# A change to a kernel

A Trainium2 kernel in raw Bass. Each change is traced through the code before it is run; then its result is given, and at the end why.

## The inputs

From the reference program:

~~~python
D_MODEL = 1024
BATCH = 1
SEQ = 1024
DEPTH = 1
DEC_BATCH = 8
DEC_SEQ = 16
PAST_LEN = 256
CHUNK = 64
HEAD_DIM = 64
ATTN_SCALE = HEAD_DIM ** -0.5
NEG_INF = -1e30
EPS = 1e-6
A_HEADS = 8
A_WIDTH = A_HEADS * HEAD_DIM
A_BACK_CHUNKS = 8
A_PAST = A_BACK_CHUNKS * CHUNK
A_BAND = (A_BACK_CHUNKS + 1) * CHUNK
REL_CLIP = 256
REL_SIZE = (CHUNK - 1) + REL_CLIP + 1
B_HEADS = 8
B_KV_HEADS = 2
B_GROUP = B_HEADS // B_KV_HEADS
B_WIDTH = B_HEADS * HEAD_DIM
B_KV_WIDTH = B_KV_HEADS * HEAD_DIM
B_WINDOW = 128
B_BACK_CHUNKS = B_WINDOW // CHUNK
B_PAST = B_BACK_CHUNKS * CHUNK
B_BAND = (B_BACK_CHUNKS + 1) * CHUNK
MIX_WIDTH = A_WIDTH + B_WIDTH
IN_WIDTH = 3 * A_WIDTH + B_WIDTH + 2 * B_KV_WIDTH
PEER_HEADS = 8
N_KEYS = 128
N_EXPERTS = N_KEYS * N_KEYS
PEER_TOPK = 16
D_KEY = 256
D_HALF = D_KEY // 2
PEER_BLOCK = 128
kernel_name = "hymba_chunk_band_swa_peer_stream_step"
_drawn_inputs = setup_inputs
def setup_inputs(seed: int = 0) -> dict:
    key = jax.random.key(seed)
    ks = jax.random.split(key, 20)
    f32 = jnp.float32
    la = min(A_PAST, PAST_LEN)
    lb = min(B_WINDOW, PAST_LEN)
    def nrm(k, shape, scale):
        return jax.random.normal(k, shape, f32) * scale
    return {
        "x_prompt": nrm(ks[0], (BATCH, SEQ, D_MODEL), 1.0),
        "x_sample": nrm(ks[1], (DEC_BATCH, DEC_SEQ, D_MODEL), 1.0),
        "cache_a_k": nrm(ks[2], (DEPTH, DEC_BATCH, la, A_HEADS, HEAD_DIM), 1.0),
        "cache_a_v": nrm(ks[3], (DEPTH, DEC_BATCH, la, A_HEADS, HEAD_DIM), 1.0),
        "cache_b_k": nrm(ks[4], (DEPTH, DEC_BATCH, lb, B_KV_HEADS, HEAD_DIM), 1.0),
        "cache_b_v": nrm(ks[5], (DEPTH, DEC_BATCH, lb, B_KV_HEADS, HEAD_DIM), 1.0),
        "norm1_g": 1.0 + nrm(ks[6], (DEPTH, D_MODEL), 0.02),
        "w_in": nrm(ks[7], (DEPTH, D_MODEL, IN_WIDTH), D_MODEL ** -0.5),
        "rel_bias": nrm(ks[8], (DEPTH, A_HEADS, REL_SIZE), 0.1),
        "sinks": nrm(ks[9], (DEPTH, B_HEADS), 0.5),
        "out_norm_a_g": 1.0 + nrm(ks[10], (DEPTH, A_WIDTH), 0.02),
        "out_norm_b_g": 1.0 + nrm(ks[11], (DEPTH, B_WIDTH), 0.02),
        "w_out": nrm(ks[12], (DEPTH, MIX_WIDTH, D_MODEL), MIX_WIDTH ** -0.5),
        "norm2_g": 1.0 + nrm(ks[13], (DEPTH, D_MODEL), 0.02),
        "w_query": nrm(ks[14], (DEPTH, D_MODEL, PEER_HEADS * D_KEY), D_MODEL ** -0.5),
        "sub_keys": nrm(ks[15], (DEPTH, PEER_HEADS, 2, N_KEYS, D_HALF), D_HALF ** -0.5),
        "expert_u": nrm(ks[16], (DEPTH, N_EXPERTS, D_MODEL), D_MODEL ** -0.5),
        "expert_v": nrm(ks[17], (DEPTH, N_EXPERTS, D_MODEL), PEER_HEADS ** -0.5),
        "norm_f_g": 1.0 + nrm(ks[18], (D_MODEL,), 0.02),
    }
def setup_inputs(seed=0):
    import zlib
    import numpy as np
    out = dict(_drawn_inputs(seed))
    spreads = {}
    factors = {'out_norm_a_g': 9.629, 'out_norm_b_g': 9.61, 'norm2_g': 8.95, 'norm_f_g': 8.414}
    for name, (base, spread) in spreads.items():
        noise = np.random.default_rng([zlib.crc32(name.encode()), seed]).standard_normal(out[name].shape)
        drawn = base * np.exp(spread * noise) if base else spread * noise
        out[name] = __import__('jax').numpy.asarray(drawn.astype(out[name].dtype))
    for name, factor in factors.items():
        out[name] = (out[name] * factor).astype(out[name].dtype)
    return out
~~~

## The kernel

This version passes the check below. Parts that the changes do not touch are left out, as marked.

~~~python
import concourse.bass as bass
from concourse import mybir
from concourse.alu_op_type import AluOpType as ALU
from contextlib import ExitStack
F32 = mybir.dt.float32
U32 = mybir.dt.uint32
BF16 = mybir.dt.bfloat16
ACT = mybir.ActivationFunctionType
AX_X = mybir.AxisListType.X
P = 128
D = 1024
KD = D // P
HD = 64
H = 8
AW = H * HD
NT_PROMPT = 8
NT = 9
# ... lines 18 to 26 left out
SCALE = HD ** -0.5
NEG = -1e30
LOWEST = -3.0e38
NKEYS = 128
TOPK = 16
# ... lines 32 to 38 stand in the diff
PE_ORDER = [("x2T",)] + [s for k in range(4) for s in [("q", k, l) for l in range(4)] + [("keys", k)]] + [("turn",)]
PE_AT = {5: [("x2T",)], 23: [("turn",)], 14: [("keys", 3)]}
for k in range(4):
    PE_AT.setdefault(6 + 2 * k, [])
    if k:
        PE_AT[6 + 2 * k] += [("keys", k - 1)]
    PE_AT[6 + 2 * k] += [("q", k, 0), ("q", k, 1)]
    PE_AT[7 + 2 * k] = [("q", k, 2), ("q", k, 3)]
# ... lines 47 to 58 stand in the diff
TILE_PARTS = item_parts(15)
class Chain:
    def __init__(self, eng, sem):
        self.eng, self.sem, self.n = eng, sem, 0
    def restart(self):
        self.settle()
        self.eng.sem_clear(self.sem)
        self.n = 0
    def mark(self, ins):
        ins.then_inc(self.sem, 1)
        self.n += 1
    def pass_on(self):
        self.eng.sem_inc(self.sem, 1)
        self.n += 1
        self.settle()
    def settle(self):
        self.eng.wait_ge(self.sem, self.n)
def invert_rms(dve, ch, r, squares, tmp, width):
    v, q = tmp[:, 0, :], tmp[:, 1, :]
    ch.mark(dve.tensor_scalar(v, squares, 1.0 / width, EPS, ALU.mult, ALU.add))
    ch.mark(dve.reciprocal(r, r))
    ch.settle()
    ch.mark(dve.tensor_tensor(q, r, r, ALU.mult))
    ch.settle()
    ch.mark(dve.tensor_tensor(q, q, v, ALU.mult))
    ch.settle()
    ch.mark(dve.tensor_scalar(q, q, -0.5, 1.5, ALU.mult, ALU.add))
    ch.settle()
    ch.mark(dve.tensor_tensor(r, r, q, ALU.mult))
    ch.settle()
def build(nc, ins, outs):
    (x_prompt, x_sample, ckT, cv, ckbT, cvb, g1, w_in, bias_a, bias_b, bias_sa, bias_sb, sinks, sink_rows,
     g_ab, w_out, g2, w_query, subk, experts, gf) = ins
    (y_p, y_s, ak_p, av_p, bk_p, bv_p, ak_s, av_s, bk_s, bv_s) = outs
    h_dram = nc.dram_tensor("h_scratch", (NT * P, D), F32, kind="Internal").ap()
    ctx = ExitStack()
    with ctx:
        def sem(name):
            return ctx.enter_context(nc.semaphore(name))
        PS = ctx.enter_context(nc.psum_tensor("PS", [P, 8, 512], F32))
# ... lines 99 to 101 left out
        arena_t = ctx.enter_context(nc.sbuf_tensor("arena", [P, ARENA], F32))
# ... lines 103 to 105 left out
        def carve(*shape):
            n = 1
            for s in shape:
                n *= s
            v = arena_t[:, top[0]:top[0] + n]
            top[0] += n
            assert top[0] <= ARENA, top[0]
            if len(shape) == 2:
                v = v.rearrange("p (a b) -> p a b", a=shape[0])
            return v
# ... lines 116 to 119 left out
        w_out_sb = carve(KD, D)
        overlay = top[0]
        bias_a_sb = carve(H, A_KEYS)
        bias_b_sb = carve(H, B_KEYS)
# ... lines 124 to 141 left out
        x_sb = [carve(D) for _ in range(2)]
        xn = carve(D)
        xT = carve(KD, P)
        o_sb = carve(D)
# ... lines 146 to 152 left out
        sink_sb = carve(H + 1)
# ... lines 154 to 160 left out
        sd = carve(H)
        es = carve(H)
# ... lines 163 to 234 left out
        def gcol(g, n):
            return g.unsqueeze(2).broadcast_to([P, n, P])
        with nc.Block() as block:
            @block.sync
            def _(sp):
# ... lines 240 to 247 left out
                sp.dma_start(sink_sb[:, 0:H], sinks[0:1, :].broadcast_to([P, H])).then_inc(const_in, 16)
                sp.dma_start(sink_sb[:, H:H + 1], sink_rows).then_inc(const_in, 16)
# ... lines 250 to 258 left out
                with sp.Fori(0, 2) as i:
                    for p in range(2):
                        sp.sem_inc(z_free, 1)
# ... lines 262 to 264 left out
                for t in range(4, NT_PROMPT):
# ... lines 266 to 270 left out
                    if t == NT_PROMPT - 1:
                        sp.dma_start(bk_p, z[:, KB]).then_inc(kv_stored, 16)
                        sp.dma_start(bv_p, z[:, VB]).then_inc(kv_stored, 16)
                    sp.wait_ge(kv_stored, 32 * (t - 3) + (32 if t == NT_PROMPT - 1 else 0))
                    sp.sem_inc(z_free, 1)
                    if t == NT_PROMPT - 1:
                        break
                    store_h(t, p)
                    if t + 2 < NT_PROMPT:
                        sp.dma_start(x_sb[p], x_prompt[(t + 2) * P:(t + 3) * P, :]).then_inc(x_in[p], 16)
                    elif t + 2 == NT_PROMPT:
                        sp.dma_start(x_sb[p], x_sample).then_inc(x_in[p], 16)
                t = NT_PROMPT
# ... lines 284 to 300 left out
                sp.wait_ge(nm_ready, 16 * NT_PROMPT)
# ... lines 302 to 310 left out
                store_h(NT_PROMPT - 1, 1)
# ... lines 312 to 320 left out
            def _(pool):
                for ahead in (z_free, o_psum, h_ready, dpT_ready, doT_ready, ds_psum, sso_ready, shifted):
                    pool.sem_inc(ahead, CREDIT)
                ch = Chain(pool, pool_chain)
                ch.mark(pool.memset(ident, 0.0))
                ch.settle()
# ... lines 327 to 332 left out
                for w in (k2, v2, kb_win, vb2):
                    ch.mark(pool.memset(w, 0.0))
                ch.mark(pool.memset(valid, NEG))
                ch.settle()
                def shift(t):
                    pool.wait_ge(o_psum, 16 * t + CREDIT)
                    ch.pass_on()
                    for blk in range(A_BLK - 1):
                        a, b = blk * P, (blk + 1) * P
                        ch.mark(pool.tensor_copy(k_win[:, :, a:b], k_win[:, :, a + P:b + P]))
                        ch.mark(pool.tensor_copy(v_win[:, blk, :], v_win[:, blk + 1, :]))
                        ch.mark(pool.tensor_copy(valid[:, a:b], valid[:, a + P:b + P]))
                        if blk == 0:
                            ch.mark(pool.tensor_copy(kb_win[:, 0:P], kb_win[:, P:2 * P]))
                            ch.mark(pool.tensor_copy(vb_win[:, 0, :], vb_win[:, 1, :]))
                        ch.settle()
                    ch.mark(pool.memset(valid[:, A_KEYS - P:A_KEYS], 0.0))
                    pool.wait_ge(z_ready, 5 * t + 5)
                    ch.pass_on()
                    ch.mark(pool.tensor_copy(v_win[:, A_BLK - 1, :], z[:, VA]))
# ... lines 353 to 364 left out
                pool.wait_ge(nm_ready, 16 * NT_PROMPT)
# ... lines 366 to 369 left out
            def _(act):
                def norm(t, u, p):
                    act.wait_ge(x_in[p], 16 * u + 16)
                    act.activation(xn, x_sb[p], ACT.Square, accum_out=ss[:, 0:1]).then_inc(ss_ready, 1)
# ... lines 374 to 398 left out
                def out_squares(t):
                    act.wait_ge(o_ready, 2 * t + 2)
                    act.activation(sc[0][:, 0:AW], o_sb[:, 0:AW], ACT.Square,
                                   accum_out=ss[:, 1:2]).then_inc(sso_ready, 1)
                    act.activation(sc[1][:, 0:AW], o_sb[:, AW:D], ACT.Square,
                                   accum_out=ss[:, 2:3]).then_inc(sso_ready, 1)
# ... lines 405 to 424 left out
                with act.Fori(0, NT_PROMPT // 2) as i:
                    for p in range(2):
                        t = 2 * i + p
                        for n in range(16):
                            w = A_KEYS if n < H else B_KEYS
                            act.wait_ge(nm_ready, 16 * t + n + 1)
                            act.activation(sc[n % 2][:, 0:w], sc[n % 2][:, 0:w], ACT.Exp, bias=nm[:, n:n + 1],
                                           accum_out=den[:, n:n + 1]).then_inc(e_ready, 1)
# ... lines 433 to 445 left out
                def stream(b, p):
                    s = sc[p]
                    act.wait_ge(dnm_ready, 3 * b + 1)
                    act.activation(s[:, 0:CA + FR], s[:, 0:CA + FR], ACT.Exp, bias=nm_s[p][:, 0:1],
                                   accum_out=den_s[p][:, 0:1]).then_inc(de_ready, 1)
                    act.wait_ge(dnm_ready, 3 * b + 3)
                    sb = s[:, CA + FR:CA + FR + CB + FR]
                    act.activation(sb, sb, ACT.Exp, bias=nm_s[p][:, 1:2],
                                   accum_out=den_s[p][:, 1:2]).then_inc(de_ready, 1)
# ... lines 455 to 465 left out
            def _(dve):
                ch = Chain(dve, dve_chain)
                def norm(t, p):
                    dve.wait_ge(rms_ready, t + 1)
                    invert_rms(dve, ch, rstd[:, 0:1], ss[:, 0:1], newton[:, :, 0:1], D)
                    dve.tensor_scalar(xn, x_sb[p], rstd[:, 0:1], None, ALU.mult).then_inc(xn_ready, 1)
                def piece(t, k):
                    if k < 2:
                        dve.wait_ge(xT_psum, 2 * t + k + 1)
                        dve.tensor_tensor(xT[:, 4 * k:4 * k + 4, :], PS[:, UNIT, :].rearrange("p (b c) -> p b c", c=P),
                                          gcol(g1_sb[:, 4 * k:4 * k + 4], 4), ALU.mult).then_inc(xT_ready, 1)
                def merge(t, p):
                    dve.wait_ge(rmso_ready, t + 1)
                    invert_rms(dve, ch, rstd[:, 1:3], ss[:, 1:3], newton, AW)
                    dve.tensor_scalar(o_sb[:, 0:AW], o_sb[:, 0:AW], rstd[:, 1:2], None, ALU.mult).then_inc(on_ready, 1)
                    dve.tensor_scalar(o_sb[:, AW:D], o_sb[:, AW:D], rstd[:, 2:3], None, ALU.mult).then_inc(on_ready, 1)
                    dve.wait_ge(oT_psum, t + 1)
                    dve.tensor_tensor(oT, PS[:, 4:6, :].rearrange("p a (b c) -> p (a b) c", c=P), gcol(g_ab_sb, KD),
                                      ALU.mult).then_inc(oT_ready, 1)
                    for c in range(2):
                        dve.wait_ge(wo_psum, 2 * t + c + 1)
                        cols = slice(512 * c, 512 * c + 512)
                        dve.tensor_tensor(x_sb[p][:, cols], PS[:, 6 + c, :], x_sb[p][:, cols],
                                          ALU.add).then_inc(h_ready, 1)
                def item(t, n):
                    q = n % 2
                    h = n % H
# ... lines 493 to 497 left out
                    if n < H:
                        dve.tensor_copy(sc[q][:, 4 * P:A_KEYS], PS[:, S_OWN, 0:P]).then_inc(s_read, 1)
                        dve.tensor_tensor(sc[q][:, 0:4 * P], PS[:, S_BANK[q], :], valid[:, 0:4 * P], ALU.add)\
                           .then_inc(s_read, 1)
                        s, bias, floor = sc[q], bias_a_sb[:, h, :], LOWEST
                    else:
                        s, bias, floor = sc[q][:, 0:B_KEYS], bias_b_sb[:, h, :], sink_sb[:, h:h + 1]
                        dve.tensor_tensor(s, PS[:, S_BANK[q], 0:B_KEYS], valid[:, A_KEYS - B_KEYS:A_KEYS],
                                          ALU.add).then_inc(s_read, 1)
                    dve.wait_ge(s_read, TILE_PARTS * t + item_parts(n))
                    ch.pass_on()
                    ch.mark(dve.tensor_tensor_reduce(s, s, bias, 1.0, floor, ALU.add, ALU.max, m_sb[:, n:n + 1]))
                    ch.settle()
                    dve.tensor_scalar(nm[:, n:n + 1], m_sb[:, n:n + 1], -1.0, None, ALU.mult)\
                       .then_inc(nm_ready, 1)
                dve.wait_ge(g1_in, 16)
                norm(0, 0)
# ... lines 515 to 519 left out
                with dve.Fori(0, NT_PROMPT // 2) as i:
                    for p in range(2):
                        t = 2 * i + p
                        dve.wait_ge(shifted, t + 1 + CREDIT)
                        for n in range(16):
                            item(t, n)
                            if n == NORM_AT:
                                norm(t + 1, 1 - p)
# ... lines 528 to 530 left out
                        dve.tensor_tensor(sd, nm[:, H:16], sink_sb[:, 0:H], ALU.add).then_inc(sd_ready, 1)
                        dve.wait_ge(es_ready, t + 1)
                        ch.mark(dve.tensor_tensor(den[:, H:16], den[:, H:16], es, ALU.add))
                        ch.settle()
                        ch.mark(dve.reciprocal(rcp, den))
                        ch.settle()
                        dve.wait_ge(o_psum, 16 * t + 16 + CREDIT)
                        for g, bank in enumerate((OA_BANK, OB_BANK)):
                            dve.tensor_tensor(
                                o_sb[:, AW * g:AW * (g + 1)].rearrange("p (h d) -> p h d", h=H),
                                PS[:, bank, :].rearrange("p (h d) -> p h d", h=H),
                                rcp[:, H * g:H * (g + 1)].unsqueeze(2).broadcast_to([P, H, HD]), ALU.mult)\
# ... lines 543 to 553 left out
                def collect(b):
                    fr = bass.ds(b * FR, FR)
                    dve.wait_ge(doT_psum, b + 1)
                    oa = PS[:, 6, :].rearrange("p (j c) -> p j c", j=4)
                    ob = PS[:, 7, 0:P].rearrange("p (n g f) -> p n g f", n=2, g=4)
                    dve.tensor_copy(xT[0:64, 0:4, fr], oa[0:64, :, 0:FR]).then_inc(doT_ready, 1)
                    dve.tensor_copy(xT[64:P, 0:4, fr], oa[64:P, :, FR:2 * FR]).then_inc(doT_ready, 1)
                    dve.tensor_copy(xT[0:64, 4:8, fr], ob[0:64, 0]).then_inc(doT_ready, 1)
                    dve.tensor_copy(xT[64:P, 4:8, fr], ob[64:P, 1]).then_inc(doT_ready, 1)
                def stream(b, p, first=False, last=False):
                    cols = (slice(0, CA + FR), slice(CA + FR, CA + FR + CB + FR))
                    for g, (bias, floor) in enumerate(((bias_sa_sb, LOWEST), (bias_sb_sb, sink_sb[:, H:H + 1]))):
                        dve.wait_ge(ds_psum, 2 * b + g + 1 + CREDIT)
                        ch.pass_on()
                        keys = cols[g].stop - cols[g].start
                        ch.mark(dve.tensor_tensor_reduce(sc[p][:, cols[g]], PS[:, 2 * g + p, 0:keys], bias,
                                                         1.0, floor, ALU.add, ALU.max, m_s[p][:, g:g + 1]))
                        ch.settle()
                        dve.tensor_scalar(nm_s[p][:, g:g + 1], m_s[p][:, g:g + 1], -1.0, None, ALU.mult)\
                           .then_inc(dnm_ready, 1)
                    dve.wait_ge(dnm_ready, 3 * b + 2)
                    dve.tensor_tensor(sd_s[p], nm_s[p][:, 1:2], sink_sb[:, H:H + 1], ALU.add)\
# ... lines 576 to 578 left out
                    if not first:
                        collect(b - 1)
                    dve.wait_ge(de_ready, 3 * b + 3)
                    ch.mark(dve.tensor_tensor(den_s[p][:, 1:2], den_s[p][:, 1:2], es_s[p], ALU.add))
                    ch.settle()
                    ch.mark(dve.reciprocal(rcp_s[p], den_s[p]))
                    ch.settle()
                    for g in range(2):
                        dve.tensor_scalar(sc[p][:, cols[g]], sc[p][:, cols[g]], rcp_s[p][:, g:g + 1], None,
                                          ALU.mult).then_inc(dp_ready, 1)
                    ch.restart()
                dve.wait_ge(qkT_ready, 4 * NT_PROMPT + 4)
# ... lines 591 to 599 left out
                collect(7)
                dve.wait_ge(do_psum, 1)
                dve.tensor_copy(o_sb[:, 0:AW], PS[:, 0, :]).then_inc(o_ready, 1)
                dve.tensor_copy(o_sb[:, AW:D].rearrange("p (n g d) -> p g n d", n=2, g=4),
                                PS[:, 1, :].rearrange("p (g n d) -> p g n d", n=2, g=4)).then_inc(o_ready, 1)
                merge(NT_PROMPT, 0)
            @block.tensor
            def _(pe):
# ... lines 608 to 636 left out
                def scores(t, n):
# ... lines 638 to 640 left out
                    if n < H:
# ... lines 642 to 648 left out
                    else:
                        kv, g = (n - H) // 4, (n - H) % 4
# ... lines 651 to 654 left out
                def turn(t, n):
# ... lines 656 to 659 left out
                    for k in range(A_BLK if n < H else 2):
# ... lines 661 to 664 left out
                def weigh(t, n):
                    pe.wait_ge(pT_ready, TILE_PARTS * t + item_parts(n))
                    if n < H:
                        cols = slice(n * HD, min(n + 2, H) * HD)
                        for k in range(A_BLK):
                            mm = pe.matmul(PS[:, OA_BANK, cols], pT[n % 2][:, k, :],
                                           v_win[:, k, cols], start=(k == 0), stop=(k == A_BLK - 1))
                    else:
                        h = n - H
                        kv = h // 4
                        for k in range(2):
                            mm = pe.matmul(PS[:, OB_BANK, h * HD:(h + 1) * HD], pT[n % 2][:, k, :],
                                           vb_win[:, k, kv * HD:(kv + 1) * HD], start=(k == 0), stop=(k == 1))
                    mm.then_inc(o_psum, 1)
# ... lines 679 to 695 left out
                with pe.Fori(0, NT_PROMPT) as t:
# ... lines 697 to 701 left out
                    for n in range(16):
# ... lines 703 to 705 left out
                        if n:
                            weigh(t, n - 1)
                        if n in PIECE_AT:
                            piece(t + 1, PIECE_AT[n])
                    weigh(t, 15)
# ... lines 711 to 748 left out
                pe.wait_ge(qkT_ready, 4 * NT_PROMPT + 4)
                stream_scores(0, 0, 0)
                pe.wait_ge(h_ready, 2 * NT_PROMPT + CREDIT)
# ... lines 752 to 763 left out
                out_project(NT_PROMPT, NT_PROMPT)
        top[0] = shared_top
        uv = [carve(2 * D) for _ in range(RING)]
        x3 = [carve(2 * D).bitcast(BF16).rearrange("p (g c) -> p g c", g=4) for _ in range(2)]
        x2 = carve(D)
        hb = [carve(D) for _ in range(2)]
# ... lines 770 to 788 stand in the diff
        fi = carve(H, TOPK)
        eidx = carve(SLOTS)
        gate = carve(SLOTS)
        expert_T = [carve(SLOTS).bitcast(U32) for _ in range(2)]
        gate_T = [carve(SLOTS) for _ in range(2)]
        gden = carve(H)
# ... lines 795 to 798 left out
        ss2 = carve(2)
        rstd2 = carve(2)
        newton2 = carve(2, 1)
        ACC, Q_BANK, K_BANK = 0, 6, 7
# ... lines 803 to 812 left out
        split_ready = sem("split_ready")
        x3_in = [sem(f"x3_in{p}") for p in range(2)]
# ... lines 815 to 818 left out
        key_psum = sem("key_psum")
        key_ready = sem("key_ready")
        halves_done = sem("halves_done")
        g_shift = sem("g_shift")
        g_exp = sem("g_exp")
        eidx_ready = sem("eidx_ready")
# ... lines 825 to 828 left out
        uv_in = [sem(f"uv_in{s}") for s in range(RING)]
# ... lines 830 to 835 left out
        ssf_ready = sem("ssf_ready")
        rmsf_ready = sem("rmsf_ready")
        y_ready = sem("y_ready")
        y_stored = sem("y_stored")
# ... lines 840 to 842 left out
        with nc.Block() as block:
            @block.sync
            def _(sp):
                sp.dma_start(hb[0], h_dram[0:P, :]).then_inc(h_in[0], 16)
                sp.dma_start(g2_bc, g2[0:1, :].broadcast_to([P, D])).then_inc(bc_in, 16)
                sp.dma_start(gf_bc, gf[0:1, :].broadcast_to([P, D])).then_inc(bc_in, 16)
                sp.dma_start(hb[1], h_dram[P:2 * P, :]).then_inc(h_in[1], 16)
                def spread(t):
                    sp.wait_ge(split_ready, 3 * t + 3)
                    if t >= 2:
                        sp.wait_ge(xb_ready, SLOTS * (t - 1))
                    for c in range(3):
                        for g in range(4):
                            sp.dma_start(x3[t % 2][32 * c:32 * c + 32, g, :], parts3[c][32 * g:32 * g + 32, :])\
# ... lines 857 to 871 stand in the diff
                sp.wait_ge(y_stored, 16 * NT)
            @block.gpsimd
            def _(pool):
                ch = Chain(pool, pool_b)
                pool.iota(rank, pattern=[[1, CAND]], base=0, channel_multiplier=0,
                          allow_small_or_imprecise_dtypes=True).then_inc(rank_ready, 1)
                pool.wait_ge(rank_ready, 1)
                ch.mark(pool.memset(pick, 0.0))
                ch.settle()
# ... lines 881 to 890 left out
                for t in range(NT):
                    pool.wait_ge(routed, t + 1)
                    for o in range(SLOTS):
                        n = t * SLOTS + o
                        tok = 32 * (o % 4) + o // 4
                        r = n % RING
                        if n >= RING and (n - RING) % 4 == 0:
                            pool.wait_ge(four_used, (n - RING) // 4 + 1)
                        pool.indirect_dma_start(
                            out=uv[r], out_offset=None, in_=experts,
# ... lines 901 to 903 left out
            def _(act):
                def route(t, step, k=0):
                    p = t % 2
                    if step == "norm":
                        act.wait_ge(h_in[p], 16 * (t // 2) + 16)
                        act.activation(x2, hb[p], ACT.Square, accum_out=ss2[:, 0:1]).then_inc(ss2_ready, 1)
                        act.wait_ge(ss2_ready, t + 1)
                        act.activation(rstd2[:, 0:1], ss2[:, 0:1], ACT.Sqrt, bias=eps, scale=1.0 / D)\
                           .then_inc(rms2_ready, 1)
                    if step == "x2T":
                        act.wait_ge(x2T_psum, t + 1)
                        act.copy(x2T.rearrange("p a b -> p (a b)"),
                                 PS[:, Q_BANK:K_BANK + 1, :].rearrange("p a b -> p (a b)")).then_inc(x2T_ready, 1)
                    if step == "q":
                        act.wait_ge(q_psum, 4 * t + k + 1)
# ... lines 919 to 924 stand in the diff
                        act.copy(s_sb[:, at:at + 4, :].rearrange("p a b -> p (a b)"), PS[:, K_BANK, :])\
                           .then_inc(key_ready, 1)
                    if step == "gates":
                        act.wait_ge(g_shift, t + 1)
                        act.activation(gate, gate, ACT.Exp).then_inc(g_exp, 1)
                    if step == "turned":
                        act.wait_ge(turn_psum, 2 * t + 2)
# ... lines 932 to 938 stand in the diff
                for step, *k in ACT_ORDER:
                    route(0, step, *k)
                for t in range(NT):
                    for f in range(FOURS):
                        if t + 1 < NT:
                            for step, *k in ACT_AT.get(f, ()):
                                route(t + 1, step, *k)
                        if t and f == SQUARES_AT:
                            squares(t - 1)
                        n = t * FOURS + f
                        act.wait_ge(dots_ready, 4 * n + 4)
                        act.activation(a_gelu[n % 2], a_dot[n % 2], ACT.Gelu).then_inc(gelu_ready, 1)
                squares(NT - 1)
            @block.vector
            def _(dve):
                ch = Chain(dve, chain_b)
                def dot(t, o):
                    n = t * SLOTS + o
                    r = n % RING
                    dve.wait_ge(xb_ready, n + 1)
                    dve.wait_ge(uv_in[r], 16 * (n // RING + 1))
                    dve.tensor_tensor_reduce(uv[r][:, 0:D], uv[r][:, 0:D], xb(n), 1.0, 0.0, ALU.mult, ALU.add,
                                             a_dot[(n // 4) % 2][:, n % 4:n % 4 + 1]).then_inc(dots_ready, 1)
                def weight(n):
                    t, f = n // FOURS, n % FOURS
                    dve.wait_ge(gelu_ready, n + 1)
                    if n >= 2:
                        dve.wait_ge(four_used, n - 1)
                    if f == 0:
                        dve.wait_ge(gate_T_ready, t + 1)
                    dve.tensor_tensor(wz[n % 2][:, :, 31], a_gelu[n % 2],
                                      gate_T[t % 2].rearrange("p (g j) -> p g j", g=4)[:, :, f], ALU.mult)\
                       .then_inc(wgt_ready, 1)
                def top16(values, left, src, idx):
                    ch.mark(dve.max(values[:, 0:8], src))
                    ch.settle()
                    ch.mark(dve.match_replace(left, values[:, 0:8], src, LOWEST))
                    ch.mark(dve.max_index(idx[:, 0:8], values[:, 0:8], src))
                    ch.settle()
# ... lines 978 to 984 stand in the diff
                        dve.wait_ge(rms2_ready, t + 1)
                        invert_rms(dve, ch, rstd2[:, 0:1], ss2[:, 0:1], newton2, D)
# ... lines 987 to 1012 stand in the diff
                        sv4 = sv.rearrange("p (h two) k -> p h two k", two=2)
                        ch.mark(dve.tensor_scalar(si4[:, hs, 0, :], si4[:, hs, 0, :], float(NKEYS), None, ALU.mult))
                        ch.settle()
                        at = 0
                        for i, w in enumerate(ROWS):
# ... lines 1018 to 1020 left out
                            for dst, v4 in ((cand, sv4), (expert_of, si4)):
                                if w == 1:
                                    a = v4[:, hs, 0, i:i + m]
                                    b = v4[:, hs, 1, 0:1].broadcast_to([P, QSP, m])
                                else:
                                    a = v4[:, hs, 0, i:i + 1].broadcast_to([P, QSP, w])
                                    b = v4[:, hs, 1, 0:w]
                                ch.mark(dve.tensor_tensor(dst[:, hs, at:at + w * m], a, b, ALU.add))
# ... lines 1029 to 1055 stand in the diff
                    if step == "gates":
                        g3 = gate.rearrange("p (h k) -> p h k", h=H)
                        dve.wait_ge(g_exp, t + 1)
                        ch.mark(dve.tensor_reduce(gden, g3, AX_X, ALU.add))
                        ch.settle()
                        ch.mark(dve.reciprocal(gden, gden))
                        ch.settle()
                        dve.tensor_tensor(g3, g3, gden.unsqueeze(2).broadcast_to([P, H, TOPK]), ALU.mult)\
                           .then_inc(gate_ready, 1)
                        ch.restart()
                    if step == "turned":
                        dve.wait_ge(turn_psum, 2 * t + 1)
# ... lines 1068 to 1082 stand in the diff
                dve.wait_ge(zeros_ready, 2)
                for step, *k in DVE_ORDER:
                    route(0, step, *k)
# ... lines 1086 to 1104 stand in the diff
            def _(pe):
                def spread_x(n):
                    t, o = n // SLOTS, n % SLOTS
                    if t >= NT:
                        return
                    if o == 0:
                        pe.wait_ge(x3_in[t % 2], 16 * 12 * (t // 2 + 1))
                    if n >= 2:
                        pe.wait_ge(dots_ready, n - 1)
                    g, j = o % 4, o // 4
                    for c in range(2):
                        mm = pe.matmul(PS[:, 2 + 2 * (n % 2) + c, :], pick[0:96, j:j + 1].broadcast_to([96, P]),
                                       x3[t % 2][0:96, g, 512 * c:512 * c + 512], start=True, stop=True)
                    mm.then_inc(xb_ready, 1)
                def weigh(n, c):
                    t, f = n // FOURS, n % FOURS
                    if c == 0:
                        pe.wait_ge(wgt_ready, n + 1)
                        if f == 0 and t:
                            pe.wait_ge(acc_free, t)
                    for g in range(4):
                        r = (4 * n + g) % RING
                        mm = pe.matmul(PS[32 * g:32 * g + 32, ACC + c, :], wz[n % 2][:, g, 31 - f:63 - f],
                                       uv[r][:, D + 512 * c:D + 512 * c + 512], start=(f == 0), stop=(f == FOURS - 1))
                    if c == 1:
                        mm.then_inc(four_used, 1)
                def route(t, step, k=0, l=0):
                    if step == "x2T":
                        pe.wait_ge(x2_ready, t + 1)
                        if t:
                            pe.wait_ge(routed, t)
                            pe.wait_ge(gate_T_ready, t)
                        for j in range(KD):
                            mm = pe.transpose(PS[:, Q_BANK + j // 4, (j % 4) * P:(j % 4 + 1) * P],
                                              x2[:, j * P:(j + 1) * P], ident)
                        mm.then_inc(x2T_psum, 1)
                    if step == "q":
                        if l == 0 and k == 0:
                            pe.wait_ge(x2T_ready, t + 1)
                        if l == 0 and k:
                            pe.wait_ge(q_ready, 4 * t + k)
                        c = (4 * k + l) * P
                        for j in range(KD):
                            mm = pe.matmul(PS[:, Q_BANK, l * P:(l + 1) * P], w_query_sb[:, j, c:c + P], x2T[:, j, :],
                                           start=(j == 0), stop=(j == KD - 1))
                        if l == 3:
                            mm.then_inc(q_psum, 1)
                    if step == "keys":
                        pe.wait_ge(q_ready, 4 * t + k + 1)
                        if k:
                            pe.wait_ge(key_ready, 4 * t + k)
                        for l in range(4):
                            mm = pe.matmul(PS[:, K_BANK, l * P:(l + 1) * P], qT2[:, l, :], subk_sb[:, 4 * k + l, :],
# ... lines 1158 to 1164 stand in the diff
                pe.wait_ge(w_query_ready, 16 * (KD + 1))
                for step, *k in PE_ORDER:
                    route(0, step, *k)
                pe.wait_ge(pick_ready, 3)
                spread_x(0)
                spread_x(1)
                for t in range(NT):
                    for f in range(FOURS):
# ... lines 1173 to 1193 stand in the diff
    import concourse.bacc as bacc
    from concourse import mybir as mb
    from concourse.bass_utils import run_bass_kernel_spmd as run
    rel = np.asarray(rel_bias)[0]
# ... lines 1198 to 1212 left out
    arrays = {
# ... lines 1214 to 1225 left out
        "w_out": np.asarray(w_out)[0],
        "g2": np.asarray(norm2_g),
        "w_query": np.asarray(w_query)[0],
        "subk": np.asarray(sub_keys)[0].transpose(3, 0, 1, 2).reshape(128, 2048),
# ... lines 1230 to 1236 stand in the diff
        sent[f"in_{name}"] = a
        ins.append(nc.dram_tensor(f"in_{name}", a.shape, mb.dt.from_np(a.dtype), kind="ExternalInput").ap())
    shapes = [(1024, 1024), (128, 1024), (512, 512), (512, 512), (128, 128), (128, 128),
              (128, 512), (128, 512), (128, 128), (128, 128)]
# ... lines 1241 to 1246 left out
~~~

## The check

Each version is built for the chip and then run in the instruction-level simulator with its race detector on. The run must end, and the outputs must be finite and agree with the reference within bounds. A version can fail by a data race, a semaphore race, a deadlock, NaN or inf, wrong values, a read of memory that it has not written, or a refusal by the build. The simulator fills memory that was never written with NaN and refuses most reads of bytes that still belong to an earlier tile.

## Change 1, to the kernel above

~~~diff
--- before.py
+++ after.py
@@ -32,7 +32,7 @@
 ROWS = [TOPK // (i + 1) for i in range(TOPK)]
 CAND = sum(ROWS)
 SLOTS = H * TOPK
-RING = 8
+RING = 10
 QSP = 2
 FOURS = SLOTS // 4
 COLLECT_AT, SQUARES_AT, FINISH_AT = 1, 2, 3
@@ -47,12 +47,14 @@
 ACT_AT = {4: [("norm",)], 6: [("x2T",)], 8: [("q", 0)], 9: [("keys", 0)], 10: [("q", 1)], 11: [("keys", 1)],
           12: [("q", 2)], 13: [("keys", 2)], 14: [("q", 3)], 15: [("keys", 3)], 22: [("gates",)], 24: [("turned",)]}
 ACT_ORDER = [s for f in sorted(ACT_AT) for s in ACT_AT[f]]
-DVE_AT = {4: [("norm",)], 6: [("split",)], 9: [("halves", 0)], 10: [("sums", 0)], 11: [("halves", 1)],
-          12: [("experts", 0)], 13: [("halves", 2)], 14: [("sums", 1)], 15: [("halves", 3)], 16: [("experts", 1)],
-          17: [("sums", 2)], 18: [("experts", 2)], 19: [("sums", 3)], 20: [("experts", 3)], 21: [("shift",)],
-          22: [("gates",)], 24: [("turned",)]}
+DVE_AT = {4: [("norm",)], 6: [("split",)], 21: [("shift",)], 22: [("gates",)], 24: [("turned",)]}
+for k in range(4):
+    pieces = [("halves", k, l) for l in range(4)] + [("sums", k), ("best", k, 0), ("best", k, 1)]
+    pieces += [("experts", k, 0), ("experts", k, 1)]
+    for i in range(3):
+        DVE_AT[9 + 3 * k + i] = pieces[3 * i:3 * i + 3]
 DVE_ORDER = [s for f in sorted(DVE_AT) for s in DVE_AT[f]]
-ARENA = 53000
+ARENA = 56000
 CREDIT = 1
 def item_parts(n):
     return 2 * (n + 1) if n < H else 2 * H + n - H + 1
@@ -770,19 +772,19 @@
         x2T = carve(KD, P)
         qT2 = carve(2 * QSP, P)
         s_sb = carve(8, P)
+        s_flat = s_sb.rearrange("p a b -> p (a b)")
         s_left = carve(P)
         g2_bc = carve(D)
         gf_bc = carve(D)
-        y_sb = carve(D)
         rank = carve(CAND)
-        onehot_w = carve(QSP * TOPK * CAND)
-        onehot = onehot_w.rearrange("p (a b) -> p a b", b=CAND)
-        parts3 = [onehot_w[:, 512 * c:512 * c + 512].bitcast(BF16) for c in range(3)]
+        shared = carve(TOPK * CAND + 2 * H * CAND)
+        onehot = shared[:, 0:TOPK * CAND].rearrange("p (a b) -> p a b", b=CAND)
+        cand = shared[:, TOPK * CAND:(TOPK + H) * CAND].rearrange("p (a b) -> p a b", b=CAND)
+        expert_of = shared[:, (TOPK + H) * CAND:].rearrange("p (a b) -> p a b", b=CAND)
+        parts3 = [shared[:, 512 * c:512 * c + 512].bitcast(BF16) for c in range(3)]
         sv = carve(16, TOPK)
         si_u = carve(16, TOPK).bitcast(U32)
         si = carve(16, TOPK)
-        cand = carve(H, CAND)
-        expert_of = carve(H, CAND)
         c_left = carve(CAND)
         fv = carve(H, TOPK)
         fi_u = carve(H, TOPK).bitcast(U32)
@@ -857,15 +859,15 @@
                               .then_inc(x3_in[t % 2], 16)
                 def store(t):
                     sp.wait_ge(y_ready, t + 1)
-                    sp.dma_start(y_p[t * P:(t + 1) * P, :] if t < NT_PROMPT else y_s, y_sb).then_inc(y_stored, 16)
+                    sp.dma_start(y_p[t * P:(t + 1) * P, :] if t < NT_PROMPT else y_s, hb[t % 2]).then_inc(y_stored, 16)
                 spread(0)
                 for t in range(NT):
                     if t >= 1:
+                        store(t - 1)
                         if t + 1 < NT:
-                            sp.wait_ge(ssf_ready, t)
+                            sp.wait_ge(y_stored, 16 * t)
                             sp.dma_start(hb[(t + 1) % 2], h_dram[(t + 1) * P:(t + 2) * P, :])\
                               .then_inc(h_in[(t + 1) % 2], 16)
-                        store(t - 1)
                     if t + 1 < NT:
                         spread(t + 1)
                 store(NT - 1)
@@ -919,6 +921,8 @@
                         act.copy(qT2.rearrange("p a b -> p (a b)"), PS[:, Q_BANK, :]).then_inc(q_ready, 1)
                     if step == "keys":
                         act.wait_ge(key_psum, 4 * t + k + 1)
+                        if k == 0:
+                            act.wait_ge(split_ready, 3 * t + 3)
                         if 4 * t + k >= 2:
                             act.wait_ge(halves_done, 4 * t + k - 1)
                         at = 4 * (k % 2)
@@ -932,7 +936,8 @@
                         act.copy(gate_T[p], PS[:, K_BANK, 0:P]).then_inc(gate_T_ready, 1)
                 def squares(t):
                     act.wait_ge(acc_free, t + 1)
-                    act.activation(hb[t % 2], y_sb, ACT.Square, accum_out=ss2[:, 1:2]).then_inc(ssf_ready, 1)
+                    act.wait_ge(halves_done, 4 * min(t + 2, NT))
+                    act.activation(s_flat, hb[t % 2], ACT.Square, accum_out=ss2[:, 1:2]).then_inc(ssf_ready, 1)
                     act.wait_ge(ssf_ready, t + 1)
                     act.activation(rstd2[:, 1:2], ss2[:, 1:2], ACT.Sqrt, bias=eps, scale=1.0 / D)\
                        .then_inc(rmsf_ready, 1)
@@ -978,7 +983,7 @@
                     ch.mark(dve.max(values[:, 8:16], left))
                     ch.settle()
                     ch.mark(dve.max_index(idx[:, 8:16], values[:, 8:16], left))
-                def route(t, step, k=0):
+                def route(t, step, k=0, h=0):
                     p = t % 2
                     hs = slice(QSP * k, QSP * (k + 1))
                     if step == "norm":
@@ -987,26 +992,29 @@
                         dve.scalar_tensor_tensor(out=x2, in0=hb[p], scalar=rstd2[:, 0:1], in1=g2_bc,
                                                  op0=ALU.mult, op1=ALU.mult).then_inc(x2_ready, 1)
                     if step == "split":
-                        left = y_sb
+                        left = s_flat
                         dve.wait_ge(x2_ready, t + 1)
                         dve.tensor_copy(parts3[0], x2).then_inc(split_ready, 1)
                         dve.wait_ge(split_ready, 3 * t + 1)
                         if t >= 2:
-                            dve.wait_ge(y_stored, 16 * (t - 1))
+                            dve.wait_ge(ssf_ready, t - 1)
                         ch.mark(dve.tensor_tensor(left, x2, parts3[0], ALU.subtract))
                         ch.settle()
                         dve.tensor_copy(parts3[1], left).then_inc(split_ready, 1)
                         dve.wait_ge(split_ready, 3 * t + 2)
                         dve.tensor_tensor(parts3[2], left, parts3[1], ALU.subtract).then_inc(split_ready, 1)
                     if step == "halves":
-                        dve.wait_ge(key_ready, 4 * t + k + 1)
-                        ch.pass_on()
-                        for j in range(4):
-                            l = 4 * k + j
-                            top16(sv[:, l, :], s_left, s_sb[:, 4 * (k % 2) + j, :], si_u[:, l, :])
-                        ch.settle()
-                        dve.sem_inc(halves_done, 1)
+                        l = 4 * k + h
+                        if h == 0:
+                            dve.wait_ge(key_ready, 4 * t + k + 1)
+                            ch.pass_on()
+                        top16(sv[:, l, :], s_left, s_sb[:, 4 * (k % 2) + h, :], si_u[:, l, :])
+                        ch.settle()
+                        if h == 3:
+                            dve.sem_inc(halves_done, 1)
                     if step == "sums":
+                        if k == 0:
+                            dve.wait_ge(x3_in[p], 16 * 12 * (t // 2 + 1))
                         ch.mark(dve.tensor_copy(si[:, 4 * k:4 * k + 4, :], si_u[:, 4 * k:4 * k + 4, :]))
                         ch.settle()
                         si4 = si.rearrange("p (h two) k -> p h two k", two=2)
@@ -1029,27 +1037,23 @@
                             at += w * m
                         assert at == CAND
                         ch.settle()
-                        for h in range(QSP * k, QSP * (k + 1)):
-                            top16(fv[:, h, :], c_left, cand[:, h, :], fi_u[:, h, :])
+                    if step == "best":
+                        l = QSP * k + h
+                        top16(fv[:, l, :], c_left, cand[:, l, :], fi_u[:, l, :])
                         ch.settle()
                     if step == "experts":
-                        if k == 0:
-                            dve.wait_ge(x3_in[p], 16 * 12 * (t // 2 + 1))
-                        ch.mark(dve.tensor_copy(fi[:, hs, :], fi_u[:, hs, :]))
-                        ch.settle()
-                        oh = onehot.rearrange("p (h k) c -> p h k c", h=QSP)
-                        for h in range(QSP):
-                            ch.mark(dve.tensor_tensor(
-                                oh[:, h], rank.unsqueeze(1).broadcast_to([P, TOPK, CAND]),
-                                fi[:, QSP * k + h, :].unsqueeze(2).broadcast_to([P, TOPK, CAND]), ALU.is_equal))
-                        ch.settle()
-                        for h in range(QSP):
-                            ch.mark(dve.tensor_tensor(
-                                oh[:, h], oh[:, h],
-                                expert_of[:, QSP * k + h, :].unsqueeze(1).broadcast_to([P, TOPK, CAND]), ALU.mult))
-                        ch.settle()
-                        dve.tensor_reduce(eidx[:, QSP * TOPK * k:QSP * TOPK * (k + 1)], onehot, AX_X, ALU.add)\
+                        l = QSP * k + h
+                        ch.mark(dve.tensor_copy(fi[:, l, :], fi_u[:, l, :]))
+                        ch.settle()
+                        ch.mark(dve.tensor_tensor(onehot, rank.unsqueeze(1).broadcast_to([P, TOPK, CAND]),
+                                                  fi[:, l, :].unsqueeze(2).broadcast_to([P, TOPK, CAND]), ALU.is_equal))
+                        ch.settle()
+                        ch.mark(dve.tensor_tensor(onehot, onehot,
+                                                  expert_of[:, l, :].unsqueeze(1).broadcast_to([P, TOPK, CAND]), ALU.mult))
+                        ch.settle()
+                        dve.tensor_reduce(eidx[:, TOPK * l:TOPK * (l + 1)], onehot, AX_X, ALU.add)\
                            .then_inc(eidx_ready, 1)
+                        dve.wait_ge(eidx_ready, H * t + l + 1)
                     if step == "shift":
                         dve.tensor_tensor(gate.rearrange("p (h k) -> p h k", h=H), fv,
                                           fv[:, :, 0:1].broadcast_to([P, H, TOPK]), ALU.subtract).then_inc(g_shift, 1)
@@ -1068,15 +1072,13 @@
                         dve.tensor_copy(expert_T[p], PS[:, Q_BANK, 0:P]).then_inc(routed, 1)
                 def collect(t):
                     dve.wait_ge(four_used, FOURS * (t + 1))
-                    if t:
-                        dve.wait_ge(y_stored, 16 * t)
-                    dve.tensor_tensor(y_sb, PS[:, ACC:ACC + 2, :].rearrange("p a b -> p (a b)"), hb[t % 2], ALU.add)\
+                    dve.tensor_tensor(hb[t % 2], PS[:, ACC:ACC + 2, :].rearrange("p a b -> p (a b)"), hb[t % 2], ALU.add)\
                        .then_inc(acc_free, 1)
                 def finish(t):
                     dve.wait_ge(rmsf_ready, t + 1)
                     invert_rms(dve, ch, rstd2[:, 1:2], ss2[:, 1:2], newton2, D)
                     ch.restart()
-                    dve.scalar_tensor_tensor(out=y_sb, in0=y_sb, scalar=rstd2[:, 1:2], in1=gf_bc,
+                    dve.scalar_tensor_tensor(out=hb[t % 2], in0=hb[t % 2], scalar=rstd2[:, 1:2], in1=gf_bc,
                                              op0=ALU.mult, op1=ALU.mult).then_inc(y_ready, 1)
                 dve.wait_ge(bc_in, 32)
                 dve.wait_ge(rank_ready, 1)
@@ -1086,19 +1088,16 @@
                 for t in range(NT):
                     for f in range(FOURS):
                         n = t * FOURS + f
-                        dot(t, 4 * f)
-                        if t and f == COLLECT_AT:
-                            collect(t - 1)
-                        if n:
-                            weight(n - 1)
-                        for o in range(4 * f + 1, 4 * f + 4):
-                            dot(t, o)
-                        if t and f == FINISH_AT:
-                            finish(t - 1)
-                        if t + 1 < NT:
-                            for step, *k in DVE_AT.get(f, ()):
+                        steps = DVE_AT.get(f, ()) if t + 1 < NT else ()
+                        for i in range(4):
+                            dot(t, 4 * f + i)
+                            if t and f == COLLECT_AT and i == 0:
+                                collect(t - 1)
+                            if t and f == FINISH_AT and i == 0:
+                                finish(t - 1)
+                            for step, *k in steps[i:i + 1]:
                                 route(t + 1, step, *k)
-                weight(NT * FOURS - 1)
+                        weight(n)
                 collect(NT - 1)
                 finish(NT - 1)
             @block.tensor
@@ -1158,7 +1157,7 @@
                                            start=True, stop=True)
                         mm.then_inc(key_psum, 1)
                     if step == "turn":
-                        pe.wait_ge(eidx_ready, 4 * t + 4)
+                        pe.wait_ge(eidx_ready, H * t + H)
                         pe.transpose(PS[:, Q_BANK, 0:P], eidx, ident).then_inc(turn_psum, 1)
                         pe.wait_ge(gate_ready, t + 1)
                         pe.transpose(PS[:, K_BANK, 0:P], gate, ident).then_inc(turn_psum, 1)
@@ -1173,21 +1172,15 @@
                         n = t * FOURS + f
                         steps = PE_AT.get(f, ()) if t + 1 < NT else ()
                         spread_x(4 * n + 2)
-                        if n:
-                            weigh(n - 1, 0)
                         spread_x(4 * n + 3)
-                        if n:
-                            weigh(n - 1, 1)
                         for step, *k in steps[:1]:
                             route(t + 1, step, *k)
                         spread_x(4 * n + 4)
-                        for step, *k in steps[1:2]:
+                        spread_x(4 * n + 5)
+                        weigh(n, 0)
+                        weigh(n, 1)
+                        for step, *k in steps[1:]:
                             route(t + 1, step, *k)
-                        spread_x(4 * n + 5)
-                        for step, *k in steps[2:]:
-                            route(t + 1, step, *k)
-                weigh(NT * FOURS - 1, 0)
-                weigh(NT * FOURS - 1, 1)
 def kernel(x_prompt, x_sample, cache_a_k, cache_a_v, cache_b_k, cache_b_v, norm1_g, w_in, rel_bias, sinks,
            out_norm_a_g, out_norm_b_g, w_out, norm2_g, w_query, sub_keys, expert_u, expert_v, norm_f_g):
     import numpy as np
@@ -1230,7 +1223,7 @@
         "experts": np.concatenate([np.asarray(expert_u)[0], np.asarray(expert_v)[0]], axis=1),
         "gf": np.asarray(norm_f_g).reshape(1, 1024),
     }
-    nc = bacc.Bacc("TRN2", target_bir_lowering=False, num_devices=1)
+    nc = bacc.Bacc("TRN2", target_bir_lowering=False, num_devices=1, dynamic_dma_scratch_size=4096)
     ins, sent = [], {}
     for name, a in arrays.items():
         a = np.ascontiguousarray(a)
~~~

### Trace

1. Hunks in order.
- `RING` 8→10: `uv` slots, `uv_in` semaphores, `four_used` waits.
- `DVE_AT` rebuilt, three pieces per f from 9 to 20; `ARENA` 53000→56000.
- Carves: `s_flat` aliases `s_sb`; `y_sb` removed; `onehot`, `cand`, `expert_of`, `parts3` share `shared`.
- SP: the store reads `hb[t % 2]`; the reload waits on `y_stored`.
- ACT "keys": new `split_ready` wait at k == 0.
- ACT `squares`: writes `s_flat`, waits on `halves_done`.
- DVE `route`: `left = s_flat`; halves, best and experts split by `h`; `x3_in` wait moved to "sums"; `eidx_ready` counts 8 per tile.
- `collect` and `finish` work in place on `hb`.
- DVE loop: steps between dots, `weight(n)` ends the group.
- PE "turn" waits `H * t + H`; `weigh(n)` follows `spread_x(4n+5)`.
- `dynamic_dma_scratch_size=4096`.

2. Space. The arena is 56000 × 4 = 224000 B per partition. The Trainium skill, "SBUF — State Buffer", gives 224 KiB active = 229376 B, less the DMA-descriptor scratch. With a 4096 B scratch, 225280 B remain, 1280 B above the arena. Other SBUF tensors are in lines left out. Inside the arena: CAND = 16+8+5+4+3+2+2+2+8×1 = 50. Growth is +4096 (`uv`), −1024 (`y_sb`), −800 (`shared` 1600 against 1600+400+400), net +2272 words against +3000 of `ARENA`. The assert holds. `parts3` needs 1536 words of 1600. Whether a 4096 B ring holds the gather descriptors, the Trainium skill does not say.

3. Ring reuse in the pool. The gate is `if n >= RING and (n - RING) % 4 == 0: wait_ge(four_used, (n - RING) // 4 + 1)`. Does each overwrite follow the last reader? n=10 writes slot 0, last held by slot-number 0 (group 0), and waits `four_used ≥ 1`. n=11, 12, 13 replace 1, 2, 3, also group 0. n=14 waits ≥2 for 4..7. Every replaced item n−10 lies in group (n−10)//4, covered by the latest wait. `dot` uses `16 * (n // RING + 1)` and `weigh` uses `(4n+g) % RING`, both consistent with 10.

4. Cycles in the main loop. Group n=0: PE issues `spread_x(2)`, `(3)` (dots ≥1, ≥2), `(4)`, `(5)` (dots ≥3, ≥4), then `weigh(0)` waiting `wgt_ready ≥ 1`. DVE does dots 0–3 (`xb_ready` ≤ 4), then `weight(0)` after gelu, which needs dots ≥ 4. That closes. Middle group n: dots 4n..4n+3 need gathers up to 4n+3. Gather 4n+2 waits `four_used ≥ n−1`, that is `weigh(n−2)`, which waits for `weight(n−2)` and, at f == 0 of a tile t ≥ 1, for `acc_free ≥ t`. No loop there.

5. Routing steps against PE position. PE at f runs `steps[:1]` before `spread_x(4n+4)` and the rest after `weigh(n)`. Keys 0 is at PE f=8 (needs ACT q0 at f=8), ACT keys 0 at f=9, DVE halves(0,0) at f=9. ACT keys 2 (f=13) waits `halves_done ≥ 4t+1`, given at DVE f=10; keys 3 (f=15) needs 4t+2, given at f=13. DVE halves 2 at f=15 and halves 3 at f=18 come after their keys. PE keys 3 at f=14 needs `key_ready ≥ 4t+3` from ACT f=13. "turn" at f=23 needs eight `eidx_ready` increments, the last at f=20. All producers sit earlier. At tile end, `spread_x` of o=0 waits `x3_in`, supplied after split at f=6.

6. SP order and deadlock. In iteration t: `store(t-1)` waits `y_ready ≥ t`, given at DVE f=3 of tile t. The reload waits `y_stored ≥ 16t`. ACT norm(t+1) at f=4 waits `h_in`; DVE norm at f=4 needs only that. `finish` precedes it in DVE order, so the chain resolves. `squares(t-1)` waits `halves_done ≥ 4·min(t+1, 9)`, reached during loop t−1; the last call needs 36 and nine routes give 36.

7. `hb` in place. Readers of `hb[p]` for tile t: ACT norm, DVE norm, then `collect` writes. DVE norm's `x2_ready` completion is waited on by DVE split, and `rms2_ready` follows ACT's read, so `collect`'s write is ordered. `squares` waits `acc_free`, `finish` waits `rmsf_ready`, the store waits `y_ready`, the reload waits `y_stored`. Can two stores be in flight on `y_stored`? `store(7)` at t=8 skips the reload wait, and `store(8)` follows; the only later wait is the final 144. Stores 0–6 are each waited on before the next. No ambiguous wait is printed.

8. `s_flat` writers. `squares(t-1)` write against DVE halves reads: closed by `halves_done`, incremented after `ch.settle()`. Split(t) writing `left` against `squares(t-2)`: `ssf_ready ≥ t−1` is exactly that activation. Against halves(t−1): same engine, settled. ACT keys 0 against split's last read: `split_ready ≥ 3t+3` is the increment of the `parts3[2]` op. Keys 1 follows that wait in ACT order. Keys(t+1) against `squares(t-1)`: ACT itself waits `ssf_ready`. `squares(t-1)` against split(t): split finished before halves(t) through `key_ready`. All pairs have a line.

9. `shared` aliasing. `parts3[0]` covers words 0–511, `[1]` 512–1023, `[2]` 1024–1535; `onehot` 0–799, `cand` 800–1199, `expert_of` 1200–1599. Sums(0) writes `cand` after `x3_in[p]`, all 12 DMAs read. `onehot` writes come later. Does split(t+1) overwrite `onehot` while the last reduce reads it? `dve.wait_ge(eidx_ready, H * t + l + 1)` follows each reduce, so no; it also closes the `is_equal` rewrite for the next head. `cand` reads in best are settled; `expert_of` reads are settled. Sums(k) rewrites its `cand` rows each tile before best reads them, so `parts3` contents do not leak.

10. Piece order and indices. Per k: f₀ halves 0,1,2; f₁ halves 3, sums, best 0; f₂ best 1, experts 0, experts 1. `steps[i:i+1]` for i 0–2 runs all three. `h` arrives as the second tuple value; l = 2k+h spans 0–7, `eidx` slices 16l. f=21, 22, 24 keep their entries. The prologue order sorts the same way.

11. `a_dot`, `a_gelu`, `wz`. Dots of group n+2 overwrite `a_dot[n%2]` after `weight(n)` waited `gelu_ready ≥ n+1`. Gelu(n+2) overwrites `a_gelu[n%2]`, read by `weight(n)`: dots of group n+2 follow `xb_ready` from `spread_x(4n+11)`, issued after `weigh(n+1)`'s predecessor `weigh(n)` waited `wgt_ready ≥ n+1`. Ordered. `wz` keeps `four_used ≥ n−1`.

12. `finish` moved to i == 0 of f=3. `newton2` and `chain_b` uses are settled, and `ch.restart()` settles before clearing; no foreign engine is shown waiting on `chain_b`. `collect` at f=1 needs `four_used ≥ 32t`; PE `weigh` at f=0 waits `acc_free ≥ t`, while dot(4) needs `spread_x(4n+4)`, issued before `weigh`. `collect` runs after that dot, so PE is released. Gather for dot 4 of the tile needs only older groups.

13. Weighing. No printed access lacks an ordering line, and no cycle appears. The riskiest new access is the `s_flat` write in split, closed by `dve.wait_ge(ssf_ready, t - 1)` and ACT's `split_ready` wait. Residual risk lies in the 1280 B SBUF margin and the smaller scratch, which rest on unseen lines. The forecast is a pass.

Verdict before the run: it passes the check (chance of passing: 66 in 100).

### Result

The version passed the check. It also gave the right result on a Trainium2 chip.

## Why change 1 passed

A near version failed with a data race:

~~~text
RaceCondition: Single-core race (core 0)
WRITE(arena) without proper synchronization with prior op READ(arena) which is DVE instruction #961, but this WRITE is only synchronized with DVE instructions through #957.
Prior Instruction I-7462 : DVE TensorTensor wait:S[split_ready]>=2 out=[dt.bfloat16@arena_set+103780:[[112000, 128], [1, 1024]]] in=[dt.float32@arena_set+47616:[[56000, 128], [1, 1024]], dt.bfloat16@arena_set+102756:[[112000, 128], [1, 1024]]] op=AluOpType.subtract  update:S[split_ready]++1
[cut]
~~~

From that version to this one:

~~~diff
--- before.py
+++ after.py
@@ -922,4 +922,6 @@
                     if step == "keys":
                         act.wait_ge(key_psum, 4 * t + k + 1)
+                        if k == 0:
+                            act.wait_ge(split_ready, 3 * t + 3)
                         if 4 * t + k >= 2:
                             act.wait_ge(halves_done, 4 * t + k - 1)
~~~

The change drops `y_sb` and sets `left = s_flat`, so split's scratch aliases `s_sb`, which ACT overwrites in "keys" with `act.copy(s_sb[:, at:at + 4, :]...)`. The old kernel was safe because `left = y_sb` was separate storage.

The copy's `key_psum` wait reaches DVE through `q_ready`, `q_psum`, `x2T_ready`, `x2T_psum` and `x2_ready`, that is, up to norm's `x2` write, which precedes split. The `halves_done` wait is skipped while `4 * t + k < 2`. The line `act.wait_ge(split_ready, 3 * t + 3)` at `k == 0` closes the gap: that count comes from the `parts3[2]` subtract, split's last read of `left`.

The near version lacks exactly that line. Its message names I-7462, a DVE subtract with `wait:S[split_ready]>=2`, so t = 0. Its bf16 output at 103780 and input at 102756 lie 1024 elements apart, matching `parts3[2]` and `parts3[1]`; the fp32 input at 47616 is `left`. The writer is cut off in the message; the only lines that differ hold back ACT's "keys" step, whose copy into `s_sb` is the write they order after that read. #957, four instructions before #961, is likely the `x2_ready` instruction.

The rule comes from the message and from the Trainium skill, "Trainium Architecture — The Big Picture": engines run independently and only semaphores order them. The near version on a chip: not run.

The trace in hindsight. Step 8 decided it: it paired ACT's keys-0 write with split's last read of `s_flat` and closed it with `split_ready ≥ 3t+3`, the wait whose absence gives the near version's race. Step 2 rested on left-out SBUF tensors and on the guess that `dynamic_dma_scratch_size=4096` sets the reserve; step 12 rested on no printed foreign wait on `chain_b`. The build settles that the 224000 B arena fits, and the correct chip run shows the 4096 B scratch served these gathers.

To carry over. When a change removes a buffer by aliasing its role onto another (`left = s_flat`), list every reader and writer under both names, and check that each cross-engine write is ordered by its waits after the last read, including the first trips where guarded waits are skipped.
